# A change to a kernel

A Trainium2 kernel in raw Bass. Each change is traced through the code before it is run; then its result is given, and at the end why.

## The inputs

From the reference program:

~~~python
D_MODEL = 1024
BATCH = 1
SEQ = 512
DEPTH = 1
HEAD_DIM = 128
HEADS_PER_GROUP = 4
ATTN_GROUPS = ((128, 1), (512, 4), (2048, 16))
N_ATTN_GROUPS = len(ATTN_GROUPS)
ATTN_HEADS = HEADS_PER_GROUP * N_ATTN_GROUPS
ATTN_QK_WIDTH = ATTN_HEADS * HEAD_DIM
ATTN_OUT_WIDTH = HEADS_PER_GROUP * HEAD_DIM
BLOCK = 128
ROPE_THETA = 500000.0
ROPE_DIM = HEAD_DIM // 4
SSM_WIDTH = 512
SSM_GROUP = 16
SSM_GROUPS = SSM_WIDTH // SSM_GROUP
SSM_STATE = 64
DT_MIN = 0.001
DT_MAX = 0.1
D_FF = -(-8 * D_MODEL // (3 * 256)) * 256
PLE_DIM = 256
EPS = 1e-6
IN_WIDTH = 3 * ATTN_QK_WIDTH + SSM_WIDTH + 2 * D_MODEL
D_RNN = 1280
RNN_BLOCK = 64
N_RNN_BLOCKS = D_RNN // RNN_BLOCK
CONV_WIDTH = 4
LRU_C = 8.0
N_HEADS_MLA = 16
QK_NOPE = 64
QK_ROPE = 32
V_HEAD = 64
Q_LORA = 384
KV_LORA = 256
ROPE_THETA_2 = 10000.0
Q_BLOCK = 128
D_FF_2 = 2816
FFN_CONV = 3
D_IN = D_RNN + Q_LORA + KV_LORA + QK_ROPE + 2 * D_MODEL
_drawn_inputs = setup_inputs
def setup_inputs(seed=0):
    out = dict(first_inputs(seed))
    for name, value in second_inputs(seed + 1).items():
        if name != "x":
            out[name + "_2"] = value
    return out
def setup_inputs(seed=0):
    import zlib
    import numpy as np
    out = dict(_drawn_inputs(seed))
    spreads = {}
    factors = {'g_mix': 4.196,
     'a_re': 64.0,
     'a_im': 3.316,
     'log_dt': 3.399,
     'b_re': 4.681,
     'b_im': 4.644,
     'c_re': 4.599,
     'c_im': 4.662,
     'b_ada_2': 3.9,
     'norm1_g_2': 8.0,
     'conv_b_2': 7.179,
     'b_gate_a_2': 64.0,
     'b_gate_x_2': 59.294,
     'q_norm_g_2': 8.0,
     'w_uq_2': 2.888,
     'kv_norm_g_2': 8.0,
     'norm2_g_2': 8.0,
     'ffn_conv_b_2': 34.467,
     'final_g_2': 7.57}
    for name, (base, spread) in spreads.items():
        noise = np.random.default_rng([zlib.crc32(name.encode()), seed]).standard_normal(out[name].shape)
        drawn = base * np.exp(spread * noise) if base else spread * noise
        out[name] = __import__('jax').numpy.asarray(drawn.astype(out[name].dtype))
    for name, factor in factors.items():
        out[name] = (out[name] * factor).astype(out[name].dtype)
    return out
~~~

## The kernel

This version passes the check below. Parts that the changes do not touch are left out, as marked.

~~~python
import math
from contextlib import ExitStack
import numpy as np
import concourse.bass as bass
from concourse import mybir
F32 = mybir.dt.float32
F32R = mybir.dt.float32r
BF16 = mybir.dt.bfloat16
I32 = mybir.dt.int32
ALU = mybir.AluOpType
ACT = mybir.ActivationFunctionType
AX = mybir.AxisListType.X
ADD, SUB, MUL, MAX, MIN = ALU.add, ALU.subtract, ALU.mult, ALU.max, ALU.min
T = 512
CB = 8
W = CB * 128
# ... lines 17 to 25 left out
SMALL = [("g_mix", 8), ("g_ffn", 8), ("g_final", 8), ("n1", 8), ("n2", 8), ("gf2", 8), ("b_ada", 48),
# ... lines 27 to 35 left out
HALF, S_N1, S_N2, S_GF = 94, 32, 40, 48
# ... lines 37 to 39 left out
for _sem, _kinds in {
        "copied": "hi_a u_raw rb_sb bT ple lat grnn uv_a gmla rows_sb sel_r vn T y4 brep qn q_sb kn k_sb v_sb raw rawb raw2 rawb2 gs fin_a kr_a",
# ... lines 42 to 71 left out
    def at(self, kind, *key):
        if self.known is None:
            return self.sem(kind), 1
        return self.sem(kind), self.known[(kind,) + key]
# ... lines 76 to 85 left out
N1 = [(2 * k, 2 * k + 1) for k in range(8)]
# ... lines 87 to 97 left out
ROWS = ((20, 21, 78), (58, 51, 52))
# ... lines 99 to 125 left out
CG, CU = (64, 65, 66), (67, 68, 69)
# ... lines 127 to 135 left out
def program(nc, blocks, wst, xT, pT, small, consts, pos1, pos2, cT, wadaT, bcmp, ccmp, gblk, spare, spare2, us, ys, shd, out):
    ctx = ExitStack()
    with ctx:
# ... lines 139 to 155 left out
                    wide[i] = t[:, :]
            with nc.sbuf_tensor(f"tile{i}", [128, T], F32) as t:
                tf.append(t[:, :])
            tr.append(sb(f"tiler{i}", [128, T], F32R)[:, :])
        B = [ctx.enter_context(nc.psum_tensor(f"bank{i}", [128, 512], F32))[:, :] for i in range(8)]
        counts = Counts(nc, ctx)
        sig, at = counts.sig, counts.at
        def now(kind):
            return counts.sem(kind), counts.total[kind]
        def F(i, n=1):
            return tf[i] if n == 1 else wide[i]
        def R(i):
            return tr[i]
        def col(name, i=0, n=1):
            return sm[:, SOFF[name] + i:SOFF[name] + i + n]
# ... lines 171 to 176 stand in the diff
            return first.get((name, m), 0) // CB
        def on_pool(c):
            return first.get(("uq", 0), 10 ** 6) // CB <= c <= first.get(("pm", 2), 0) // CB
        def lo_at(c):
            return at("log" if on_pool(c) else "lov", c)
        m_prev, m_diag, m_blk = 0, 128, 256
        def prob(h, n):
            o = 1280 * (h % 2) + (1152, 896, 512, 0)[n]
            return wide[PM][:, o:o + (n + 1) * 128]
        def tensor(e):
            count = [0]
            def blk(name, k, m, bank, hi, lo, start, stop):
                n = count[0]
                count[0] += 1
                c = n // CB
                if n == 0:
                    e.wait_ge(*at("lo_a"))
                elif n % CB == 0 or n == 4:
                    e.wait_ge(*lo_at(c))
                blocks[n:n + 1] = [(name, k, m[1] if type(m) is tuple else m)]
                first.setdefault((name, m), n)
                done[name, m] = n
                o = c % NHL * W + n % CB * 128
                e.matmul(bank, whi[:, o:o + 128], hi, start=start, stop=False)
                e.matmul(bank, whi[:, o:o + 128], lo, start=False, stop=False)
                e.matmul(bank, wlo[:, o:o + 128], hi, start=False, stop=stop).then_inc(*sig("blk", n))
            def proj(name, m, bank, ops, ks=None, k0=0, need=None):
                for k in range(len(ops)) if ks is None else ks:
                    if need:
                        e.wait_ge(*at("oplo", need, k))
                    hi, lo = ops[k]
                    blk(name, k0 + k, m, bank, R(hi), R(lo), k == 0, k == len(ops) - 1)
            def proj2(a, ma, ba, b, mb, bb, ops, need, k0=0):
# ... lines 210 to 219 stand in the diff
                for j in range(4):
                    ins = e.matmul(bank[:, j:j + 1], F(acc)[:, j * 128:(j + 1) * 128], ones[:, 0:1], start=True, stop=True,
                                   skip_group_check=True)
                ins.then_inc(*sig("tot", name))
            def total2(name, acc, bank):
                e.wait_ge(*at("acc", name, 6))
                for j in range(4):
                    e.matmul(bank[:, j:j + 1], F(acc)[:, j * 128:(j + 1) * 128], ones[:, 0:1], start=j == 0, stop=False,
                             skip_group_check=True)
            def total3(name, tmp, bank):
                e.wait_ge(*at("sq", name, 7))
                for j in range(4):
                    ins = e.matmul(bank[:, j:j + 1], F(tmp)[:, j * 128:(j + 1) * 128], ones[:, 0:1], start=False, stop=True,
                                   skip_group_check=True)
                ins.then_inc(*sig("tot", name))
# ... lines 235 to 247 left out
            for k in range(8):
# ... lines 249 to 251 left out
                if k == 5:
                    total("n1", 59, B[2])
                if k == 6:
                    spread("n1", 60, B[3])
# ... lines 256 to 342 left out
                if h == 0:
                    e.wait_ge(*at("wts"))
                    e.wait_ge(*at("sel_r"))
                for g in range(3):
                    if h:
                        e.wait_ge(*at("omul", h - 1, g))
                    e.matmul(B[2 + g], R(SELR)[0:64, h * 128:(h + 1) * 128], R(SHARE[g])[0:64, :], start=True, stop=True).then_inc(*sig("bc", h, g))
            for a in range(17):
                b = a - 1
                att = 0 <= b < 12
                j, phase = (a - 3) // 3, (a - 3) % 3
                if not 0 <= j < 4:
                    phase = None
                for part in range(3):
                    s = 3 * a + part
# ... lines 358 to 365 stand in the diff
                    proj("in", m, bank, N1, range(4))
                    if att and part == 0 and b:
                        score(b, 0)
                    if att and part == 1 and b % 3 == 0:
                        score(b, 1)
                    if att and part == 2 and b % 3 == 0:
                        e.wait_ge(*at("p", b, 1))
                        turn(B[3], PR[1], 4, "ptr1", b)
                    proj("in", m, bank, N1, range(4, 8))
                    if part == 0:
                        if b == 0:
                            score(0, 0)
                        if att:
                            e.wait_ge(*at("v_sb", b))
                            if b:
                                e.wait_ge(*at("pt0", b - 1))
                            else:
                                e.wait_ge(*at("u_raw", 3))
# ... lines 384 to 405 left out
            proj("in", 55, B[4], N1)
            freed = [("gate", 14), ("gate", 13), ("omul", 3, 0), ("omul", 3, 1)]
            def bank(*freed_by):
                e.wait_ge(*at(*freed[-4]))
                freed.append(freed_by)
# ... lines 411 to 415 left out
            for m in range(8):
                proj("gb", m, bank("gb_s", m), Y_OP, need=None if m else "y")
                proj("ga", m, bank("ga_ev", m), Y_OP)
            ba, bb = bank("h_out", 0), bank("h_out", 1)
            proj2("out", 0, ba, "out", 1, bb, N1, "mg")
            for m in range(2, 8):
                proj("out", m, bank("h_out", m), N1)
            for m in range(8):
                proj("pp", m, bank("ple", m), P_OP, need=None if m else "pl")
# ... lines 425 to 428 left out
            for hf in range(2):
                for m in range(11 * hf, 11 * hf + 11):
                    ba, bb = bank("silu", m), bank("fu_ev", m)
                    if m == 0:
                        proj2("fg", m, ba, "fu", m, bb, N1, "n2")
                    else:
                        proj("fg", m, ba, N1)
                        proj("fu", m, bb, N1)
# ... lines 437 to 445 left out
            proj2("pg", 0, ba, "pg", 1, bb, N1, "h2")
            for m in range(2, 8):
                proj("pg", m, bank("pg_s", m), N1)
            def gate_rnn(i):
                e.wait_ge(*at("conv", i))
                if i == 0:
                    e.wait_ge(*at("gw", 4))
                else:
                    e.wait_ge(*at("lru_i", i - 1))
                for c in range(2):
                    for x in range(2):
                        of, to = slice(64 * x, 64 * x + 64), slice(64 * (x ^ c), 64 * (x ^ c) + 64)
                        o = i % 2 * 256 + c * 128 + 64 * x
                        ins = e.matmul(B[4 + c][to, :], F(GW[i // 2])[of, o:o + 64], F(XC[i])[of, :], start=True, stop=True)
                    ins.then_inc(*sig("lru_g", i, c))
            ba, bb = bank("raw", 0), bank("raw", 1)
            for k in range(8):
                e.wait_ge(*at("oplo", "xs", k))
                proj("in2", 0, ba, XS, [k])
                proj("in2", 1, bb, XS, [k])
                if k == 3:
                    total("r12", 52, B[4], 8)
                if k == 5:
                    spread("r12", 48, B[6])
                if k == 6:
                    total("r1", 72, B[5])
# ... lines 472 to 478 stand in the diff
                elif m == 15:
                    b_ = bank("krsh")
# ... lines 481 to 488 stand in the diff
                if m == 18:
                    spread("nk", 75, B[6])
                if m == 19:
                    e.wait_ge(*at("x2", 7))
                    spread("nq", 71, B[7])
            for hf in range(2):
                bs = []
                for k in range(2):
                    n = count[0]
                    count[0] += 4
                    c = n // CB
                    if n % CB == 0:
                        e.wait_ge(*lo_at(c))
                    blocks[n:n + 4] = [("uv", k, hf * 4 + x) for x in range(4)]
                    first.setdefault(("uv", hf), n)
                    o = c % NHL * W + n % CB * 128
# ... lines 505 to 689 left out
            def bank2(x, *freed_by):
                e.wait_ge(*at(*freed[-4]))
                freed.append(freed_by)
# ... lines 693 to 701 left out
            for k in range(8):
                e.wait_ge(*at("oplo", "xs2", k))
                proj("up", 0, ba, XS2, [k])
                proj("up", 22, bb, XS2, [k])
                if k == 3:
                    total("n3", 24, B[6])
                if k == 5:
                    spread("n3", 25, B[7])
            p = 2
            for hf in range(2):
                for m in range(11 * hf if hf else 1, 11 * hf + 11):
                    if m == 1:
                        proj3(("up", 1, bank2(2, "cv_g", 1)), ("up", 23, bank2(3, "cv_u", 1)), ("up", 2, bank2(4, "cv_g", 2)), N1, "n3")
                    elif m == 2:
                        proj("up", 24, bank2(5, "cv_u", 2), N1)
                    else:
                        proj("up", m, bank2(p, "cv_g", m), N1)
                        proj("up", 22 + m, bank2(p + 1, "cv_u", m), N1)
# ... lines 720 to 747 left out
        def scalar(e):
            ready = [0]
            def prep(b):
                for c in range(ready[0], min(b // CB + 3, NCHUNK)):
                    e.wait_ge(*at("w%d" % (c % NRAW), c))
                    if c >= NHL:
                        e.wait_ge(*at("blk", CB * (c - NHL + 1) - 1))
                    e.activation(whi[:, c % NHL * W:(c % NHL + 1) * W], raw[:, c % NRAW * W:(c % NRAW + 1) * W],
                                 ACT.Copy).then_inc(*sig("hi", c))
                    ready[0] = c + 1
            def start_of(name, m):
                prep(first.get((name, m), 0))
# ... lines 760 to 767 left out
            for k in range(9):
# ... lines 769 to 780 left out
                if k in (2, 4, 6):
                    prep(4 * k - 2 * CB)
                if k:
                    square("n1", k - 1, F(X_RAW[k - 1]), 59, (60, 61))
            prep(3 * CB)
            def halves(name, n, w, ops, k0=0):
                for k in range(k0, n):
                    e.wait_ge(*at("w", name, k))
                    e.activation(R(ops[k][0]), F(w[k % len(w)]), ACT.Copy).then_inc(*sig("ophi", name, k))
                    if name == "n1":
                        if k in (0, 3, 4, 6):
                            u_raw((0, None, None, 1, 2, None, 3)[k])
                        elif k in (2, 5):
                            prep((k // 3 + 4) * CB)
            def u_raw(j):
                e.wait_ge(*made("in", 36 + j))
                e.activation(F(U[j]).rearrange("p (r c) -> p c r", r=4), B[4 + j].rearrange("p (c r) -> p c r", r=4),
                             ACT.Copy).then_inc(*sig("u_raw", j))
            halves("n1", 8, (62, 63, 65), N1)
            def rope_table():
                e.wait_ge(*at("oplo", "n1", 7))
# ... lines 802 to 851 left out
            for a in range(17):
                b = a - 1
                att = 0 <= b < 12
                m0 = a % 3 * 4 + a // 3
# ... lines 856 to 858 left out
                if a < 12:
                    start_of("in", m0)
# ... lines 861 to 881 left out
                if a < 12:
                    d = DIL[a % 3]
                    start_of("in", 12 + m0)
                    e.wait_ge(*made("in", m0))
# ... lines 886 to 889 left out
                else:
                    start_of("in", 41 + 3 * (a - 12))
                    gate(3 * (a - 12))
                if att:
                    e.wait_ge(*at("vtr", b))
                    e.activation(F(VN[b % 2]), B[4], ACT.Copy).then_inc(*sig("vn", b))
                    exps(b, 0)
                if a == 13:
                    for g in range(3):
                        rows(0, g)
                if a == 14:
                    e.wait_ge(*at("selp"))
                    e.activation(R(SELR)[0:64, :], F(SELP)[0:64, :], ACT.Copy).then_inc(*sig("sel_r"))
                if a == 15:
                    attn_hi(0)
# ... lines 905 to 911 stand in the diff
                    if a == 0:
                        rope_table()
                else:
                    start_of("in", 42 + 3 * (a - 12))
                    gate(3 * (a - 12) + 1)
                if phase == 0:
                    ssm_b(j)
                    ssm_again(j)
                if phase == 1 and not (att and b % 3 == 0):
                    ssm_direct(j)
                if att:
                    if b % 3 == 0:
                        exps(b, 1)
                    e.wait_ge(*at("ptr0", b))
                    w = 384 if b % 3 == 0 else 512
# ... lines 927 to 955 left out
            for m in range(8):
                start_of("gb", m)
                if m:
                    e.wait_ge(*at("mg", m - 1))
                    e.activation(R(N1[m - 1][0]), F(GATE[m - 1]), ACT.Copy).then_inc(*sig("ophi", "mg", m - 1))
# ... lines 961 to 966 left out
            e.activation(R(N1[7][0]), F(GATE[7]), ACT.Copy).then_inc(*sig("ophi", "mg", 7))
# ... lines 968 to 976 left out
            for m in range(8):
# ... lines 978 to 980 left out
                if m >= 4:
                    halves("n2", m - 3, NORMED, N1, m - 4)
            prep(first.get(("fg", 0), 0))
            halves("n2", 8, NORMED, N1, 4)
# ... lines 985 to 990 left out
            for hf in range(2):
# ... lines 992 to 1015 left out
                for m in range(8):
                    if m >= 2:
                        start_of("fd", (hf, m))
                    if hf:
                        e.wait_ge(*at("h_fd", 1, m))
                        e.activation(R(N1[m][0]), F(HS[m]), ACT.Copy).then_inc(*sig("ophi", "h2", m))
# ... lines 1022 to 1051 left out
            def lru_sigmoids(i):
                e.wait_ge(*at("lru_g", i, 0))
                e.activation(F(XR[i]), B[4], ACT.Sigmoid, bias=col("ba", i)).then_inc(*sig("lru_r", i))
                e.wait_ge(*at("lru_g", i, 1))
                for x in range(2):
                    to, of = slice(64 * x, 64 * x + 64), slice(64 - 64 * x, 128 - 64 * x)
                    ins = e.activation(F(XX[i])[to, :], B[5][of, :], ACT.Sigmoid, bias=col("bx", i)[to, :])
                ins.then_inc(*sig("lru_i", i))
            def lru_tanh(i):
                e.wait_ge(*at("lru_ix", i))
                e.activation(F(XC[i]), F(XR[i]), ACT.Tanh, scale=stat[:, ST_SP + 50 + i:ST_SP + 51 + i]).then_inc(*sig("lru_t", i))
            def lru_exp(i):
                e.wait_ge(*at("lru_m", i))
                e.activation(F(XR[i]), F(XR[i]), ACT.Exp, scale=stat[:, ST_SP + 60 + i:ST_SP + 61 + i]).then_inc(*sig("lru_e", i))
# ... lines 1066 to 1070 left out
            for m in range(2, 24):
                prep(first.get(("in2", 0), 0) + (8 * m + 16 if m < 4 else 8 * m))
                if 11 <= m <= 15:
                    i = m - 11
                    e.wait_ge(*made("in2", 10 + i))
                    e.activation(F(LAT[i]), B[(10 + i) % 4], ACT.Copy).then_inc(*sig("lat", i))
                    if i < 3:
                        e.wait_ge(*at("lat", i))
                        square("nq", i, F(LAT[i]), 72, (30, 31))
                    else:
                        e.wait_ge(*at("lat", i))
                        square("nk", i - 3, F(LAT[i]), 73, (32, 33))
                if m >= 17:
                    i = m - 17
                    if i == 0:
                        for k in range(8):
# ... lines 1087 to 1096 stand in the diff
                if m == 15:
                    for i in range(5, 10):
                        lru_exp(i)
                if m == 16:
                    for i in range(5):
                        lru_sqrt(i)
                if m == 17:
                    for i in range(5, 10):
                        lru_sqrt(i)
                if m == 19:
                    for k in range(2):
                        e.wait_ge(*at("w", "kl", k))
                        e.activation(R(KL[k][0]), F(LAT[3 + k]), ACT.Copy).then_inc(*sig("ophi", "kl", k))
                if m == 20:
                    for k in range(3):
                        e.wait_ge(*at("w", "ql", k))
                        e.activation(R(QL[k][0]), F(LAT[k]), ACT.Copy).then_inc(*sig("ophi", "ql", k))
                if m == 21:
                    e.wait_ge(*at("kr"))
                    e.activation(F(KM[0])[64:96, :], F(KR)[64:96, :], ACT.Copy, scale=SC2)
                    e.activation(F(KM[1])[0:32, :], F(KR)[0:32, :], ACT.Copy, scale=SC2).then_inc(*sig("kr_a"))
                if m >= 21:
# ... lines 1119 to 1225 left out
            for m in range(8):
                if m >= 2:
                    start_of("pm", m)
                e.wait_ge(*at("gmla", m))
                e.activation(F(GMLA[m]), F(GMLA[m]), ACT.Sigmoid).then_inc(*sig("gmla_s", m))
                if m:
                    e.wait_ge(*at("mg2", m - 1))
                    e.activation(R(NN[m - 1][0]), F(GMLA[m - 1]), ACT.Copy).then_inc(*sig("ophi", "mg2", m - 1))
            prep(first.get(("out2", 0), 0))
            e.wait_ge(*at("mg2", 7))
            e.activation(R(NN[7][0]), F(GMLA[7]), ACT.Copy).then_inc(*sig("ophi", "mg2", 7))
            prep(first.get(("out2", 0), 0) + 8)
            for m in range(8):
                if m >= 2:
                    start_of("out2", m)
# ... lines 1241 to 1247 stand in the diff
                if k == 0:
                    for i in range(2):
# ... lines 1250 to 1256 stand in the diff
                e.activation(F(70 + i), F(70 + i), ACT.Identity, bias=stat[:, 237 + i:238 + i]).then_inc(*sig("rawb2", i))
            p = 0
# ... lines 1259 to 1265 stand in the diff
                    if m:
                        e.wait_ge(*made("up", m))
                    else:
                        e.wait_ge(*at("rawb2", 0))
                    if m >= 3:
                        e.wait_ge(*at("oplo", "ua", m - 3))
# ... lines 1272 to 1278 stand in the diff
                        e.wait_ge(*made("up", 22 + m))
                    else:
                        e.wait_ge(*at("rawb2", 1))
                    e.activation(F(CU[m % 3]), B[(p + 1) % 4] if m else F(71), ACT.Identity, bias=col("fcb", 22 + m),
                                 scale=col("fcw", 110 + m)).then_inc(*sig("cv1", m))
                    p += 2
                m = 11 * hf + 10
                prep(first.get(("dn", (hf, 0)), 0))
                e.wait_ge(*at("ua", m))
                e.activation(R(ACTS2[10][0]), F(CG[m % 3]), ACT.Copy).then_inc(*sig("ophi", "ua", m))
                prep(first.get(("dn", (hf, 0)), 0) + 16)
                p += 8
                for m in range(8):
                    if m >= 2:
                        start_of("dn", (hf, m))
# ... lines 1294 to 1306 left out
        def vector(e):
            ready = [0]
            def prep(b):
                for c in range(ready[0], min(b // CB + 3, NCHUNK)):
                    ready[0] = c + 1
                    if not on_pool(c):
                        h = c % NHL * W
                        e.wait_ge(*at("hi", c))
                        e.tensor_tensor(wlo[:, h:h + W], raw[:, c % NRAW * W:(c % NRAW + 1) * W], whi[:, h:h + W].bitcast(F32),
                                        SUB).then_inc(*sig("lov", c))
            def start_of(name, m):
                prep(first.get((name, m), 0))
# ... lines 1319 to 1336 left out
            def scaled(name, n, src, g, rb, w, ops, ahead=()):
                e.wait_ge(*at("rb", name))
                for k in range(n + 1):
# ... lines 1340 to 1344 left out
                    if k:
                        low(name, k - 1, F(w[(k - 1) % len(w)]), *ops[k - 1])
                    if k in ahead:
                        prep((ahead.index(k) + 4) * CB)
            def modulated(name, rb, w, ops, so, sh, ahead):
                for k in range(9):
                    if k in (3, 6):
                        prep(ahead + (0 if k == 3 else 8))
                    if 3 <= k < 8:
                        e.wait_ge(*at("oplo", name, k - 3))
                    if k < 8:
                        e.scalar_tensor_tensor(out=F(w[k % 3]), in0=F(HS[k]), scalar=scl[:, so + k:so + k + 1], in1=rb, op0=MUL,
                                               op1=MUL).then_inc(*sig("w", name, k))
                    if k:
                        hi, lo = ops[k - 1]
                        e.wait_ge(*at("ophi", name, k - 1))
                        e.scalar_tensor_tensor(out=R(lo), in0=F(w[(k - 1) % 3]), scalar=mod[:, sh + k - 1:sh + k],
                                               in1=R(hi).bitcast(F32), op0=ADD, op1=SUB).then_inc(*sig("oplo", name, k - 1))
# ... lines 1363 to 1381 left out
            for k in range(8):
# ... lines 1383 to 1394 left out
                if k in (2, 4, 6):
                    prep(4 * k - 2 * CB)
                if k >= 2:
                    add_up("n1", k - 1, 59, (60, 61))
            add_up("n1", 7, 59, (60, 61))
            prep(2 * CB)
            then(e.tensor_tensor(x_, are, dt, MUL))
            then(e.tensor_scalar(x_, x_, 1.0 / 256, None, MUL))
            then(e.tensor_scalar(e_, x_, 1.0 / 720, 1.0 / 120, MUL, ADD))
            for c in (1.0 / 24, 1.0 / 6, 0.5, 1.0):
                then(e.tensor_tensor(e_, e_, x_, MUL))
                then(e.tensor_scalar(e_, e_, c, None, ADD))
            then(e.tensor_tensor(e_, e_, x_, MUL))
            variance("n1", B[2], 1024, ST_1)
            e.wait_ge(*at("pos1"))
            then(e.tensor_copy(F(RS1), F(43).bitcast(I32)))
            then(e.tensor_scalar(F(43), F(RS1), col("if1"), None, MUL))
            e.wait_ge(*at("ident"))
            diagonal("n1", ST_1, 60)
            prep(3 * CB)
            scaled("n1", 8, X_RAW, lambda k: col("g_mix", k), B[3], (62, 63, 65), N1, (3, 6))
            sincos("ang1", F(43), F(44))
# ... lines 1417 to 1423 stand in the diff
            def decay():
                for _ in range(8):
                    then(e.scalar_tensor_tensor(out=e_, in0=e_, scalar=2.0, in1=e_, op0=ADD, op1=MUL))
                then(e.tensor_scalar(mag, e_, 1.0, None, ADD))
                e.wait_ge(*at("sin", 0))
                e.wait_ge(*at("cos", 0))
                e.tensor_tensor(bre, mag, cs, MUL)
                e.tensor_tensor(bim, mag, sn, MUL)
                e.tensor_tensor(den, are, are, MUL)
                then(e.tensor_tensor(u1, aim, aim, MUL))
                e.tensor_scalar(nr, bre, 1.0, None, SUB)
                then(e.tensor_tensor(den, den, u1, ADD))
                e.reciprocal(den, den)
                e.tensor_tensor(zre, nr, are, MUL)
                e.tensor_tensor(u1, bim, aim, MUL)
# ... lines 1439 to 1488 left out
            def top(b, part):
# ... lines 1490 to 1492 left out
                if g:
                    then(e.tensor_reduce(stat[:, ST_M + g * 16 + h:ST_M + g * 16 + 16:4], bank.rearrange("p (n c) -> p n c", n=4),
                                         AX, MAX))
                    n0, n1 = 0, 4
                else:
                    n0, n1 = 2 * part, 2 * part + 2
# ... lines 1499 to 1503 left out
                e.tensor_scalar(scl[:, 4 * (b % 2) + n0:4 * (b % 2) + n1], stat[:, c + 4 * n0:c + 4 * n1 - 3:4], -SCALE, None,
# ... lines 1505 to 1526 left out
            def relative():
                m0, m1, m2 = (F(s)[0:4, :] for s in ROWS[0])
                mx = F(MX)[0:4, :]
                e.wait_ge(*at("rows_sb", 1, 2))
                then(e.tensor_tensor(mx, m0, m1, MAX))
# ... lines 1532 to 1564 left out
            for a in range(17):
                b = a - 1
                att = 0 <= b < 12
                m0 = a % 3 * 4 + a // 3
# ... lines 1569 to 1571 left out
                if a < 12:
                    start_of("in", m0)
# ... lines 1574 to 1590 left out
                if a < 12:
                    start_of("in", 12 + m0)
# ... lines 1593 to 1606 left out
                if a < 12:
                    start_of("in", 24 + m0)
# ... lines 1609 to 1630 left out
            for m in range(8):
                start_of("gb", m)
                if m:
                    low("mg", m - 1, F(GATE[m - 1]), *N1[m - 1])
# ... lines 1635 to 1642 left out
            low("mg", 7, F(GATE[7]), *N1[7])
# ... lines 1644 to 1659 left out
            scaled("n2", 8, HS, lambda k: col("g_ffn", k), B[7], NORMED, N1)
# ... lines 1661 to 1700 left out
            def modulation():
                e.wait_ge(*at("ada", 47))
                then(e.tensor_tensor(mod[:, :], F(PART)[:, 0:48], col("b_ada", 0, 48), ADD))
                e.scalar_tensor_tensor(out=scl[:, S_N1:S_N1 + 8], in0=mod[:, 8:16], scalar=1.0, in1=col("n1", 0, 8), op0=ADD, op1=MUL)
                then(e.scalar_tensor_tensor(out=scl[:, S_N2:S_N2 + 8], in0=mod[:, 32:40], scalar=1.0, in1=col("n2", 0, 8), op0=ADD,
# ... lines 1706 to 1708 left out
            for hf in range(2):
# ... lines 1710 to 1734 left out
                for m in range(8):
                    if m >= 2:
                        start_of("fd", (hf, m))
                    if hf and m >= 2:
                        low("h2", m - 1, F(HS[m - 1]), *N1[m - 1])
                    e.wait_ge(*made("fd", (hf, m)))
                    e.tensor_tensor(F(HS[m]), F(HS[m]), B[(p + m) % 4], ADD).then_inc(*sig("h_fd", hf, m))
                    if hf and m == 0:
                        low("h2", 0, F(HS[0]), *N1[0])
# ... lines 1744 to 1751 left out
            low("h2", 7, F(HS[7]), *N1[7])
# ... lines 1753 to 1757 left out
            def raw_lo(name, k, ops, so):
                hi, lo = ops[k]
# ... lines 1760 to 1784 left out
            modulated("nn", B[6], SILU, NN, S_GF, 0, first.get(("in2", 0), 0) + 8)
# ... lines 1786 to 1809 left out
            def lru_max(i):
                e.wait_ge(*at("lru_t", i))
                e.tensor_tensor(F(XC[i]), F(XC[i]), F(RST), MAX).then_inc(*sig("lru_m", i))
# ... lines 1813 to 1826 left out
                e.tensor_tensor(F(75), B[3], F(RC2), MUL)
                e.stream_shuffle(F(47), B[3], SHUF).then_inc(*sig("krsh"))
                e.wait_ge(*at("krsh"))
                then(e.tensor_tensor(F(47), F(47), F(RS2), MUL))
                e.tensor_tensor(F(KR), F(75), F(47), ADD).then_inc(*sig("kr"))
            def latent(name, n, tiles, gname, rb, ops):
                e.wait_ge(*at("rb", "n" + name[0]))
                for k in range(n):
                    e.scalar_tensor_tensor(out=F(tiles[k]), in0=F(tiles[k]), scalar=col(gname, k), in1=rb, op0=MUL,
                                           op1=MUL).then_inc(*sig("w", name, k))
            for m in range(2, 24):
                prep(first.get(("in2", 0), 0) + (8 * m + 16 if m < 4 else 8 * m))
                if m == 2:
                    conv(0)
                if m <= 10:
# ... lines 1842 to 1849 stand in the diff
                    add_up("nq", 2, 72, (30, 31))
                if 12 <= m <= 14:
                    for i in range(2 * (m - 12), min(2 * (m - 11), 5)):
                        lru_in(i)
                if m == 15:
                    add_up("nk", 1, 73, (32, 33))
                if m == 16:
                    rope_k()
                    for i in range(5, 10):
                        lru_in(i)
                if m == 17:
                    variance("nk", B[4], 256, ST_K)
                    variance("nq", B[5], 384, ST_Q)
                    for i in range(2):
                        lru_x(i)
# ... lines 1865 to 1975 left out
            ready[0] = first.get(("pm", 2), 0) // CB + 1
# ... lines 1977 to 1990 left out
            prep(first.get(("out2", 0), 0))
            low("mg2", 7, F(GMLA[7]), *NN[7])
            prep(first.get(("out2", 0), 0) + 8)
            for m in range(8):
                if m >= 2:
                    start_of("out2", m)
                if m >= 2:
                    add_up("n3", m - 1, 24, (25, 26))
                if m:
                    raw_lo("xs2", m - 1, XS2, S_N2)
                e.wait_ge(*at("h%d" % m, 2))
                e.wait_ge(*made("out2", m))
                e.scalar_tensor_tensor(out=F(HS[m]), in0=B[m % 4], scalar=mod[:, 16 + m:17 + m], in1=F(HS[m]), op0=MUL,
                                       op1=ADD).then_inc(*sig("h_o2", m))
            add_up("n3", 7, 24, (25, 26))
# ... lines 2006 to 2014 stand in the diff
            prep(first.get(("up", 0), 0) + 24)
            def conv2(t, bk, mt):
                then(e.scalar_tensor_tensor(out=F(t)[:, 1:512], in0=bk[:, 0:511], scalar=col("fcw", 44 + mt), in1=F(t)[:, 1:512],
                                            op0=MUL, op1=ADD))
                return e.scalar_tensor_tensor(out=F(t)[:, 2:512], in0=bk[:, 0:510], scalar=col("fcw", mt), in1=F(t)[:, 2:512],
                                              op0=MUL, op1=ADD)
            p = 0
# ... lines 2022 to 2034 stand in the diff
                    e.wait_ge(*at("cv_s", m))
                    e.tensor_tensor(F(CG[m % 3]), F(CG[m % 3]), F(CU[m % 3]), MUL).then_inc(*sig("ua", m))
                    p += 2
                m = 11 * hf + 10
                prep(first.get(("dn", (hf, 0)), 0))
                low("ua", m, F(CG[m % 3]), *ACTS2[10])
                prep(first.get(("dn", (hf, 0)), 0) + 16)
                for m in range(8):
                    if m >= 2:
                        start_of("dn", (hf, m))
                    if hf and m >= 2:
                        add_up("fin", m - 1, 64, (65, 66))
                    e.wait_ge(*made("dn", (hf, m)))
                    e.scalar_tensor_tensor(out=F(HS[m]), in0=B[(p + m) % 4], scalar=mod[:, 40 + m:41 + m], in1=F(HS[m]), op0=MUL,
# ... lines 2049 to 2056 left out
        def gpsimd(e):
            ready = [0]
            def prep(b):
                for c in range(ready[0], min(b // CB + 3, NCHUNK)):
                    ready[0] = c + 1
                    if on_pool(c):
                        h = c % NHL * W
                        e.wait_ge(*at("hi", c))
                        e.tensor_tensor(wlo[:, h:h + W], raw[:, c % NRAW * W:(c % NRAW + 1) * W], whi[:, h:h + W].bitcast(F32),
                                        SUB).then_inc(*sig("log", c))
            def start_of(name, m):
                prep(first.get((name, m), 0))
# ... lines 2069 to 2107 left out
            root("n1", ST_1)
# ... lines 2109 to 2116 left out
            for j in range(4):
                e.wait_ge(*at("u_raw", j))
# ... lines 2119 to 2240 left out
            prep(first.get(("up", 0), 0))
            root("n3", ST_N3)
            prep(CB * NCHUNK)
        def sync(e):
            ready = [0]
            def chunks(n):
                for c in range(ready[0], min(n, NCHUNK)):
                    ready[0] = c + 1
                    if c >= NRAW:
                        e.wait_ge(*lo_at(c - NRAW))
                    e.dma_start(raw[:, c % NRAW * W:(c % NRAW + 1) * W], wst[c]).then_inc(*sig("w%d" % (c % NRAW), c, by=16))
            def until(name, m):
                chunks(chunk_at(name, m) + 6)
            e.dma_start(sm[:, :], small[:, :]).then_inc(*sig("small", by=16))
            e.dma_start(raw[:, 0:512], wst[0][:, 0:512]).then_inc(*sig("sp0", "w", by=16))
            for k in range(8):
# ... lines 2257 to 2260 left out
                if k in (2, 4):
                    chunks(k // 2 + 1)
            e.dma_start(ident[:, :], consts[:, 0:128]).then_inc(*sig("ident", by=16))
            chunks(4)
            e.dma_start(F(43).bitcast(I32), pos1[:, :]).then_inc(*sig("pos1", by=16))
            chunks(5)
            e.dma_start(F(64), consts[:, 0:512]).then_inc(*sig("cst", by=16))
            e.dma_start(F(45), bcmp[:, :]).then_inc(*sig("bcmp", by=16))
            e.dma_start(F(CCP), ccmp[:, :]).then_inc(*sig("ccmp", by=16))
            def load_shift(x, so):
                e.wait_ge(*at("mod") if x == 0 else at("ada", 49))
                e.dma_start(shd[x], mod[:, so:so + 8]).then_inc(*sig("shd", x, by=16))
                e.wait_ge(*at("shd", x))
                e.dma_start(F(CR, 2), shd[x].rearrange("p k -> (p k)").unsqueeze(0).to_broadcast([128, 1024])).then_inc(
                    *sig("shr", x, by=16))
            def load_u(j):
                e.wait_ge(*at("us%d" % j))
                if j:
                    e.wait_ge(*at("c", j - 1))
                src = us[j].rearrange("(k q) (r c) -> q k r c", k=4, r=4)
# ... lines 2281 to 2287 stand in the diff
            until("in", 25)
            e.wait_ge(*at("sin", 1))
            load_u(0)
            for j in range(4):
                if j == 3:
                    until("in", 43)
                    e.wait_ge(*at("sc", 11, 0))
                    e.dma_start(F(SELP)[0:64, :], consts[0:64, 640:1152]).then_inc(*sig("selp", by=16))
                until("in", (3 * j + 6) % 3 * 4 + (3 * j + 6) // 3 if j < 2 else 40 + 9 * (j - 2))
                e.wait_ge(*at("y4", j))
                e.dma_start(ys[j], F(Y4)).then_inc(*sig("ysd", j, by=16))
                if j < 3:
                    load_u(j + 1)
                e.wait_ge(*at("ysd", j))
                dst = F(YJ[j]).rearrange("p (i c) -> p i c", i=4)
# ... lines 2303 to 2305 left out
            until("ap", 7)
# ... lines 2307 to 2310 left out
            until("pp", 0)
            e.wait_ge(*made("ga", 7))
            e.dma_start(F(POS2).bitcast(I32), pos2[:, :]).then_inc(*sig("pos2", by=16))
            until("pp", 7)
            e.wait_ge(*at("rb", "n2"))
            e.dma_start(F(CR, 2), cT[:, :]).then_inc(*sig("cT", by=16))
            for m in range(51):
                if m >= 3:
                    u = m - 3
                    if u < 18:
                        until("fu" if u % 2 else "fg", u // 2 + 2)
                    elif u < 26:
                        until("fd", (0, max(u - 18, 0)))
                    elif u < 45:
                        until("fu" if u % 2 else "fg", (u - 8) // 2 + 2)
                    else:
                        until("fd", (1, u - 45))
                    e.wait_ge(*at("ada", u))
                e.dma_start(F(WADA[m % 3], 2), wadaT[m]).then_inc(*sig("wa%d" % (m % 3), m, by=16))
            until("fd", (1, 3))
            load_shift(0, 0)
            until("fd", (1, 4))
            e.wait_ge(*at("ada", 48))
            e.dma_start(F(WADA[0], 2), wadaT[51]).then_inc(*sig("wa0", 51, by=16))
            until("fd", (1, 5))
            load_shift(1, 24)
            until("pg", 1)
# ... lines 2338 to 2340 left out
            for k in range(8):
                until("in2", 3 + k)
                e.wait_ge(*at("x2", k))
                e.dma_start(spare[k], F(HS[k])).then_inc(*sig("h%d" % k, 1, by=16))
            for m in range(8):
                if m < 7:
                    until("pr", m + 1)
                e.wait_ge(*at("pr_ev", m))
                e.dma_start(spare2[m], F(GRNN[m])).then_inc(*sig("sp%d" % m, 0, by=16))
            until("pm", 2)
# ... lines 2351 to 2362 left out
            chunks(NCHUNK)
# ... lines 2364 to 2394 left out
def lay_out(x):
# ... lines 2396 to 2399 left out
    parts = dict(
        g_mix=columns(x["g_mix"], 8), g_ffn=columns(x["g_ffn"], 8), g_final=columns(x["g_final"], 8),
        n1=columns(x["norm1_g_2"], 8), n2=columns(x["norm2_g_2"], 8), gf2=columns(x["final_g_2"], 8),
# ... lines 2403 to 2444 left out
def stream(x, blocks):
# ... lines 2446 to 2452 left out
    ws = {"in": x["w_in"][0], "ap": x["w_attn_proj"][0], "ga": x["w_glu_a"][0], "gb": x["w_glu_b"][0],
# ... lines 2454 to 2457 left out
          "up": x["w_up_2"][0], "dn": x["w_down_2"][0]}
    out = np.zeros((NCHUNK, 128, CB * 128), f)
    for n, (name, k, m) in enumerate(blocks):
        out[n // CB, :, (n % CB) * 128:(n % CB + 1) * 128] = ws[name][k * 128:(k + 1) * 128, m * 128:(m + 1) * 128]
    return out
def kernel(**inputs):
# ... lines 2464 to 2469 left out
    wst = nc.dram_tensor("wst", (NCHUNK, 128, CB * 128), F32, kind="ExternalInput").ap()
# ... lines 2471 to 2482 left out
~~~

## The check

Each version is built for the chip and then run in the instruction-level simulator with its race detector on. The run must end, and the outputs must be finite and agree with the reference within bounds. A version can fail by a data race, a semaphore race, a deadlock, NaN or inf, wrong values, a read of memory that it has not written, or a refusal by the build. The simulator fills memory that was never written with NaN and refuses most reads of bytes that still belong to an earlier tile. The race detector takes semaphore waits and drains, with what follows from them, as order. Queue order serves between TensorE's matmuls and transposes, except in the row-tile case below; on another engine it does not order a compute instruction's write after an earlier compute instruction's read, whatever the distance. It also counts as data races, when nothing orders them, two engines on one PSUM bank and 32-partition quadrant, reads included; two matmuls from different row tiles of one tiling mode into one bank and quadrant; and two Pool instructions in which different Q7 cores both read or both write the same 16 partitions, the cores being counted from each operand's start partition. A wait on an engine's compute instruction covers its earlier compute instructions. Most reads of SBUF or PSUM bytes last written under another tensor's name are refused, padding included.

## Change 1, to the kernel above

~~~diff
--- before.py
+++ after.py
@@ -171,6 +171,8 @@
         def half(ap, c):
             return ap[:, 256 * c:256 * c + 256].rearrange("p (i c) -> p i c", i=16)
         first, done = {}, {}
+        def up_at(m, x):
+            return first.get(("up", 0), 0) + 16 * m + 8 * x if m in (1, 2) else first.get(("up", m + 22 * x), 0)
         def made(name, m):
             return at("blk", done[name, m])
         def chunk_at(name, m):
@@ -210,10 +212,12 @@
                 for k in range(len(ops)):
                     proj(a, ma, ba, ops, [k], k0, need)
                     proj(b, mb, bb, ops, [k], k0)
-            def proj3(a, b, c, ops, need):
+            def proj3(a, b, c, ops, need, freed_by=None):
                 for k in range(len(ops)):
                     proj(*a, ops, [k], 0, need)
                     proj(*b, ops, [k])
+                    if freed_by and k == 0:
+                        e.wait_ge(*at(*freed_by))
                     proj(*c, ops, [k])
             def total(name, acc, bank, last=7):
                 e.wait_ge(*at("acc", name, last))
@@ -358,8 +362,7 @@
                     m = part * 12 + a % 3 * 4 + a // 3 if a < 12 else 40 + s - 36
                     if a == 0:
                         if part == 0:
-                            e.wait_ge(*at("u_raw", 0))
-                            proj3(("in", 0, B[0]), ("in", 12, B[1]), ("in", 24, B[4]), N1, "n1")
+                            proj3(("in", 0, B[0]), ("in", 12, B[1]), ("in", 24, B[4]), N1, "n1", ("u_raw", 0))
                         continue
                     e.wait_ge(*free_a(s - 2))
                     bank = B[s % 2]
@@ -472,7 +475,6 @@
             ba, bb = bank("conv", 2), bank("conv", 3)
             proj3(("in2", 2, ba), ("in2", 3, bb), ("in2", 4, bank("conv", 4)), NN, "nn")
             spread("r1", 30, B[7])
-            gate_rnn(0)
             for m in range(5, 24):
                 if m < 10:
                     b_ = bank("conv", m)
@@ -481,8 +483,8 @@
                 else:
                     b_ = bank("lat", m - 10) if m < 15 else bank("grnn", m - 16)
                 proj("in2", m, b_, NN)
-                if m < 14:
-                    gate_rnn(m - 4)
+                if m < 15:
+                    gate_rnn(m - 5)
                 if m == 16:
                     total("nk", 73, B[4], 1)
                     total("nq", 72, B[5], 2)
@@ -905,7 +907,7 @@
                 if a == 16:
                     attn_hi(3)
                 if a < 12:
-                    start_of("in", 24 + m0)
+                    prep(first.get(("in", 24 + m0), 0) if a else 6 * CB)
                     e.wait_ge(*made("in", 12 + m0))
                     e.activation(F(RN)[32:64, :], B[(3 * a + 1) % 2][0:32, :], ACT.Copy).then_inc(*sig("kn", a))
                     e.activation(perm(F(KT[a % 2]), d), nat(B[(3 * a + 1) % 2], d), ACT.Copy).then_inc(*sig("k_sb", a))
@@ -1087,10 +1089,10 @@
                             e.wait_ge(*at("h%d" % k, 1))
                     e.wait_ge(*made("in2", 16 + i))
                     e.activation(F(GRNN[i]), B[i % 4], ACT.Copy).then_inc(*sig("grnn", i))
-                if 4 <= m <= 13:
-                    lru_sigmoids(m - 4)
                 if 5 <= m <= 14:
-                    lru_tanh(m - 5)
+                    lru_sigmoids(m - 5)
+                if 6 <= m <= 15:
+                    lru_tanh(m - 6)
                 if m == 11:
                     for i in range(5):
                         lru_exp(i)
@@ -1241,7 +1243,7 @@
                 e.wait_ge(*at("h_o2", m))
                 square("n3", m, F(HS[m]), 24, (25, 26))
                 e.activation(R(XS2[m][0]), F(HS[m]), ACT.Copy, scale=scl[:, S_N2 + m:S_N2 + m + 1]).then_inc(*sig("ophi", "xs2", m))
-            prep(first.get(("up", 0), 0))
+            prep(first.get(("up", 0), 0) + 8)
             for k in range(8):
                 e.wait_ge(*at("w", "n3", k))
                 e.activation(R(N1[k][0]), F(CU[k % 3]), ACT.Identity, bias=mod[:, 24 + k:25 + k]).then_inc(*sig("ophi", "n3", k))
@@ -1250,7 +1252,7 @@
                         e.wait_ge(*made("up", 22 * i))
                         e.activation(F(70 + i), B[i], ACT.Copy).then_inc(*sig("raw2", i))
                 if k in (1, 4):
-                    prep(first.get(("up", 0), 0) + 8 * (k // 4 + 1))
+                    prep(first.get(("up", 0), 0) + 8 * (k // 4 + 2))
             prep(first.get(("up", 0), 0) + 24)
             for i in range(2):
                 e.wait_ge(*at("rawn2", i))
@@ -1259,7 +1261,7 @@
             for hf in range(2):
                 for m in range(11 * hf, 11 * hf + 11):
                     if m:
-                        prep(first.get(("up", m), 0) + (8 if m < 4 else 0))
+                        prep(up_at(m, 0) + (8 if m < 4 else 0))
                     if m % 11:
                         e.wait_ge(*at("ua", m - 1))
                         e.activation(R(ACTS2[(m - 1) % 11][0]), F(CG[(m - 1) % 3]), ACT.Copy).then_inc(*sig("ophi", "ua", m - 1))
@@ -1272,7 +1274,7 @@
                     e.activation(F(CG[m % 3]), B[p % 4] if m else F(70), ACT.Identity, bias=col("fcb", m), scale=col("fcw", 88 + m)).then_inc(
                         *sig("cv0", m))
                     if m:
-                        prep(first.get(("up", 22 + m), 0) + (16 if m == 1 else 8 if m < 4 else 0))
+                        prep(up_at(m, 1) + (8 if m < 4 else 0))
                     e.wait_ge(*at("cv_g", m))
                     e.activation(F(CG[m % 3]), F(CG[m % 3]), ACT.Silu).then_inc(*sig("cv_s", m))
                     if m:
@@ -1417,7 +1419,7 @@
             e.wait_ge(*at("cst"))
             e.tensor_copy(identb[:, :], F(64)[:, 0:128])
             e.tensor_copy(maskb[:, :], F(64)[:, 128:512]).then_inc(*sig("masks"))
-            start_of("in", 24)
+            prep(6 * CB)
             e.wait_ge(*at("sin", 1))
             e.wait_ge(*at("cos", 1))
             then(e.tensor_scalar(F(RS1), F(RS1), col("sg1"), None, MUL))
@@ -1842,8 +1844,8 @@
                     conv(m - 1)
                 if 4 <= m < 12:
                     x2(m - 4)
-                if 6 <= m <= 15:
-                    lru_max(m - 6)
+                if 7 <= m <= 16:
+                    lru_max(m - 7)
                 if m == 13:
                     add_up("nq", 1, 72, (30, 31))
                 if m == 14:
@@ -2006,9 +2008,10 @@
             raw_lo("xs2", 7, XS2, S_N2)
             prep(first.get(("up", 0), 0))
             variance("n3", B[6], 1024, ST_N3)
+            prep(first.get(("up", 0), 0) + 8)
             diagonal("n3", ST_N3, 25)
             e.wait_ge(*at("rb", "n3"))
-            modulated("n3", B[7], CU, N1, S_N2, 24, first.get(("up", 0), 0) + 8)
+            modulated("n3", B[7], CU, N1, S_N2, 24, first.get(("up", 0), 0) + 16)
             for i in range(2):
                 e.wait_ge(*at("raw2", i))
                 e.tensor_tensor(F(70 + i), F(70 + i), B[7], MUL).then_inc(*sig("rawn2", i))
@@ -2022,13 +2025,13 @@
             for hf in range(2):
                 for m in range(11 * hf, 11 * hf + 11):
                     if m:
-                        prep(first.get(("up", m), 0) + (8 if m < 4 else 0))
+                        prep(up_at(m, 0) + (8 if m < 4 else 0))
                     if m % 11:
                         low("ua", m - 1, F(CG[(m - 1) % 3]), *ACTS2[(m - 1) % 11])
                     e.wait_ge(*at("cv0", m))
                     conv2(CG[m % 3], B[p % 4] if m else F(70), m).then_inc(*sig("cv_g", m))
                     if m:
-                        prep(first.get(("up", 22 + m), 0) + (16 if m == 1 else 8 if m < 4 else 0))
+                        prep(up_at(m, 1) + (8 if m < 4 else 0))
                     e.wait_ge(*at("cv1", m))
                     conv2(CU[m % 3], B[(p + 1) % 4] if m else F(71), 22 + m).then_inc(*sig("cv_u", m))
                     e.wait_ge(*at("cv_u", m))
@@ -2281,7 +2284,7 @@
                 for r in range(4):
                     e.dma_start(F(U4)[32 * r:32 * r + 32, :].rearrange("q (k c) -> q k c", k=4), src[:, :, 3 - r, :]).then_inc(
                         *sig("u4", j, r, by=16))
-            until("in", 24)
+            chunks(12)
             for j in range(4):
                 e.wait_ge(*at("u", j))
                 e.dma_start(us[j], F(U[j])).then_inc(*sig("us%d" % j, by=16))
~~~

### Trace

1. Hunks in order.
 - New helper `up_at(m, x)`: block indices for `("up", …)`, pure Python.
 - `proj3` gains `freed_by`, a wait placed before the third bank's k = 0 matmul.
 - At a = 0, the wait on `("u_raw", 0)` moves into `proj3`; banks B[0], B[1], B[4].
 - TensorE: `gate_rnn(0)` before the loop is dropped; the loop now calls `gate_rnn(m - 5)` for m = 5..14; banks B[4], B[5].
 - ScalarE: at a = 0 the prep becomes `6 * CB`.
 - ScalarE: `lru_sigmoids(m - 5)` for m = 5..14 and `lru_tanh(m - 6)` for m = 6..15.
 - ScalarE: up preps before and inside the k loop go 8 blocks further; the later ones use `up_at`.
 - VectorE: `start_of("in", 24)` becomes `prep(6 * CB)`.
 - VectorE: `lru_max(m - 7)` for m = 7..16.
 - VectorE: one more prep before `diagonal`, `modulated` looks 8 blocks further, then `up_at`.
 - Sync: `until("in", 24)` becomes `chunks(12)`.

2. `proj3` at a = 0. Does B[4] get written before ScalarE's `u_raw(0)` has read it? The third projection is the only one on B[4]; its first matmul comes after `e.wait_ge(*at(*freed_by))` with `freed_by` = `("u_raw", 0)`, tested at k == 0. B[0] and B[1] now start without that wait. What used those banks earlier, if anything did, is in omitted lines and cannot be judged. ScalarE's `u_raw(0)` runs in `halves("n1", …)` after the `ophi` of k = 0, and needs `made("in", 36)`. TensorE's k = 0 step waits only on `oplo` n1 0, so no circle appears there.

3. Prep to `6 * CB`. `prep(48)` covers chunks up to 8. The three interleaved projections in 0, 12, 24 start at one common point, so `first` of ("in", 24) is two blocks after ("in", 0). ScalarE and VectorE are given the same figure 48, so VectorE's `hi` waits are matched by ScalarE's prep at a = 0, after `start_of("in", m0)`. ScalarE places it before `made("in", 12)`. VectorE reaches its prep before the `sin`/`cos` waits. NHL and NRAW are in omitted lines; sync's `chunks(12)` feeds chunks 0..11, at least the 0..8 required. Its wait for c >= NRAW is on the lo of chunk c - NRAW, whose distance is not printed.

4. `up_at`. Block order on TensorE: up 0 and up 22 interleaved (16 blocks), then up 1, 23, 2 interleaved (24), then up 24 (8). With f = first of up 0: `up_at(1,0)` = f+16, `up_at(1,1)` = f+24, `up_at(2,0)` = f+32, `up_at(2,1)` = f+40, which is exactly up 24's start. For m = 3 and beyond it returns `first` of the real block. Both engines use identical expressions, so their rings advance alike: VectorE's f+16 prep at `modulated` k = 3 is met by ScalarE's prep after k = 1, and f+24 at k = 6 by the prep after k = 4. VectorE has by then issued `w` 0..2 and 0..5, enough for ScalarE to get there. Closed.

5. LRU on TensorE, by hand. m = 5: projection in2 5, then `gate_rnn(0)`: wait `conv` 0, wait `gw`, writes B[4], B[5]. m = 6: `gate_rnn(1)` waits `lru_i` 0. m = 14: `gate_rnn(9)` waits `lru_i` 8. All ten calls remain. ScalarE's `lru_sigmoids(0)` at m = 5 waits `lru_g` 0; the last is i = 9 at m = 14. `total("nk", 73, B[4], 1)` and `total("nq", 72, B[5], 2)` follow at m = 16. Do those overwrite B[4]/B[5] before sigmoid 9 read them? `total` waits on `("acc", "nk", 1)`; VectorE's `add_up("nk", 1, …)` needs ScalarE's square at m = 15, issued on ScalarE after `lru_sigmoids(9)` at m = 14. A wait on an engine's compute instruction covers its earlier compute instructions, so for B[4] the read is ordered. For B[5] the matmuls are behind the nk total on the same queue.

6. The pace of ScalarE and VectorE in that loop. Both begin each trip with `prep(first.get(("in2", 0), 0) + (8 * m + 16 if m < 4 else 8 * m))`. Let F be the chunk of in2 0. From m = 6 on, trip m readies chunks up to F + m + 2, one new chunk per trip. (m = 3 reached F+7, so m = 4 and 5 add none.) VectorE waits `at("hi", c)` for each such chunk; ScalarE increments it.
 - m = 7, VectorE: `lru_max(0)` waits `lru_t` 0, issued by ScalarE at m = 6. Fine.
 - m = 11, ScalarE: prep to F+13, then `lru_sigmoids(6)`, `lru_tanh(5)`, then `lru_exp(0..4)`, which needs `lru_m` 4. VectorE gives `lru_max(4)` at m = 11, after its own prep to F+13, whose `hi` ScalarE issued at the head of its m = 11 trip. `lru_t` 4 came at ScalarE m = 10. Closes.

7. m = 15, ScalarE: prep to F+17; `lat` 4 and its square; `lru_tanh(9)`; then `if m == 15: for i in range(5, 10): lru_exp(i)`. `lru_exp(9)` executes `e.wait_ge(*at("lru_m", 9))`. Who increments `lru_m` 9? VectorE, now with `lru_max(m - 7)`, at m = 16 rather than 15.

8. VectorE's m = 16 trip starts with `prep(first + 128)`, which takes in chunk F+18 and waits `at("hi", F+18)` before reaching `lru_max(9)`. Could `on_pool(F+18)` skip it? It starts at the chunk of `("uq", 0)`. TensorE lays down in2 columns 0..23 (192 blocks, chunks F..F+23) before any later name, so F+18 belongs to VectorE. Could ScalarE have issued `hi` F+18 already? Its preps in the printed loop reach only F+17 by m = 15; F+18 comes at the head of m = 16, behind `lru_exp(9)`. Lines 1066 to 1070 are omitted, but the printed pace matches VectorE's in the passing loop.

9. The circle: ScalarE at m = 15 waits for `lru_m` 9; VectorE issues it only after `hi` F+18; ScalarE issues `hi` F+18 only after that wait. Each engine executes its stream in order, so neither wait can be met. In the old order `lru_max(9)` stood at m = 15, whose prep to F+17 ScalarE had already served. The shift moved the producer past a prep but left `lru_exp(5..9)` at m == 15. This does not depend on timing.

10. Weighing. Steps 2 to 5 show no failure in the printed lines, apart from any unseen earlier users of B[0] and B[1]. The circle in steps 7 to 9 is certain on every schedule. The forecast is a hang with ScalarE stuck on `lru_m` 9 and VectorE on `hi` F+18.

Verdict before the run: it deadlocks (chance of passing: 4 in 100).

### Result

The version deadlocked.

~~~text
DeadlockException: Deadlock detected!
simulate(): machine quiescent with 65 timeline(s) still parked — deadlock:
  core 0 I-10423: parked on SemWait { wait: SyncWait { sync_type: semaphore, id: 130, ant_name: Some("s_lru_dve"), wait_mode: sem_ge_imm, wait_value: Some(27), wait_reg: None }, receive_overhead_ns: 8 }
  core 0 I-13304: parked on SemWait { wait: SyncWait { sync_type: semaphore, id: 154, ant_name: Some("s_hi"), wait_mode: sem_ge_imm, wait_value: Some(171), wait_reg: None }, receive_overhead_ns: 7 }
  core 0 I-15144: parked on SemWait { wait: SyncWait { sync_type: semaphore, id: 194, ant_name: Some("s_var"), wait_mode: sem_ge_imm, wait_value: Some(5), wait_reg: None }, receive_overhead_ns: 35 }
[cut]
~~~

## Trying a fix

Steps 7 to 9 found this circle. The parked `s_hi` wait for 171 fits VectorE before `lru_max(9)`; `s_lru_dve` 27 is likely ScalarE's wait in `lru_exp(9)`. The message is cut. The repair must issue `lru_m` 9 before VectorE's `m == 16` prep.

~~~diff
--- before.py
+++ after.py
@@ -1845,6 +1845,8 @@
                 if 4 <= m < 12:
                     x2(m - 4)
-                if 7 <= m <= 16:
+                if 7 <= m <= 15:
                     lru_max(m - 7)
+                if m == 15:
+                    lru_max(9)
                 if m == 13:
                     add_up("nq", 1, 72, (30, 31))
~~~

At m = 15 VectorE's prep needs only chunks that ScalarE served at the head of its own m = 15. `lru_max(9)` then waits for `lru_t` 9, which ScalarE issues before `lru_exp(5)`, so the circle is open. All ten maxima remain, once each. The semaphore counts follow the calls. The risk left is a later fault in the shifted `up` preps or in left-out tile uses that the hang hid; their printed order holds, so a pass is likely. Chance of passing: 86 in 100.

The patched version passed the check.

The run confirms that the circle is gone and that this check finds no second fault behind it; the patched version was not run on a chip. The patch cures the fault and keeps ten maxima. It gives up a trip of distance between `lru_t` 9 and `lru_max(9)`. "The repair must issue `lru_m` 9 before VectorE's `m == 16` prep" is false: `lru_exp(9)` could move to ScalarE's m = 16, behind its prep. No hunk was tested alone.

## Why change 1 failed

The rule is in the code: each engine runs its stream in order, so a wait must not stand ahead of an increment that its producer needs. Before the change `lru_max(m - 6)` issued number 9 at m = 15, after a prep that ScalarE had already served. A chip would hang too: the Trainium skill's page on debugging hangs names unsatisfiable semaphore waits as a cause.

The trace in hindsight. The forecast was right. Steps 7 to 9 decided it. The parked `s_hi` wait is where they put it; that `s_lru_dve` 27 is the wait on `lru_m` 9 fits them, but the semaphore's kinds stand in left-out lines.

Step 2 is false in "TensorE's k = 0 step waits only on `oplo` n1 0": its third projection also waits on `("u_raw", 0)`, and `blk` waits `lo_at(c)` where a block starts a chunk. The conclusion there stands.

Step 3's NHL and NRAW distances and step 2's question of earlier users of B[0] and B[1] rested on left-out lines. The patched version passes with `proj3`, `chunks(12)` and `prep(6 * CB)` unchanged, which settles those doubts for this check. Step 8's appeal to the omitted lines 1066 to 1070 is borne out by the `s_hi` wait.

To carry over. When a pipeline stage is shifted by one trip, check every consumer pinned to a fixed trip such as `if m == 15`, and see whether its producer now stands behind a wait, such as one in a prep, for work that the consumer's engine issues later.
